# A change to a kernel

A Trainium2 kernel in raw Bass. Each change is traced through the code before it is run; then its result is given, and at the end why.

## The inputs

From the reference program:

~~~python
D_MODEL = 1024
BATCH = 1
SEQ = 256
DEPTH = 2
CHUNK = 64
GDN_HEADS = 8
GDN_DK = 128
GDN_DV = 128
GDN_CONV = 4
GDN_QK = GDN_HEADS * GDN_DK
GDN_V = GDN_HEADS * GDN_DV
GDN_IN = 2 * GDN_QK + 2 * GDN_V + 2 * GDN_HEADS
GDN_DT_MIN = 1e-3
GDN_DT_MAX = 1e-1
S5_GROUP = 16
S5_GROUPS = D_MODEL // S5_GROUP
S5_STATE = 64
S5_DT_MIN = 1e-3
S5_DT_MAX = 1e-1
D_FF = 11 * D_MODEL // 4
N_EXPERTS = 8
TOP_K = 2
D_FF_EXPERT = D_FF // 2
N_EVEN = (DEPTH + 1) // 2
N_ODD = DEPTH // 2
ALPHA = (2 * DEPTH) ** 0.25
BETA_INIT = (8 * DEPTH) ** -0.25
LN_EPS = 1e-5
NORM_EPS = 1e-6
DEPTH_2 = 1
PLE_DIM = 256
CONV_WIDTH = D_MODEL // 2
CONV_HEADS = 8
CONV_K = 3
SGU_WIDTH = D_MODEL // 2
SGU_HEADS = 8
SGU_HEAD_DIM = SGU_WIDTH // SGU_HEADS
CHUNK_2 = 128
MIX_WIDTH = CONV_WIDTH + SGU_WIDTH
IN_PROJ_WIDTH = 3 * CONV_WIDTH + 2 * SGU_WIDTH
N_GROUPS = 4
EXPERTS_PER_GROUP = 8
TOP_K_INNER = 2
D_EXPERT = D_MODEL // 2
EPS = 1e-6
_drawn_inputs = setup_inputs
def setup_inputs(seed=0):
    out = dict(first_inputs(seed))
    for name, value in second_inputs(seed + 1).items():
        if name != "x":
            out[name + "_2"] = value
    return out
def setup_inputs(seed=0):
    import zlib
    import numpy as np
    out = dict(_drawn_inputs(seed))
    spreads = {}
    factors = {'gdn_norm_g': 2.873,
     's5_lam_re': 8.0,
     's5_b_re': 3.083,
     's5_c_re': 3.142,
     'moe_b_router': 8.0,
     'g_sgu_2': 3.185,
     'b_group_2': 6.615,
     'b_router_2': 3.582,
     'g_ple_2': 7.891}
    for name, (base, spread) in spreads.items():
        noise = np.random.default_rng([zlib.crc32(name.encode()), seed]).standard_normal(out[name].shape)
        drawn = base * np.exp(spread * noise) if base else spread * noise
        out[name] = jnp.asarray(drawn.astype(out[name].dtype))
    for name, factor in factors.items():
        out[name] = (out[name] * factor).astype(out[name].dtype)
    return out
~~~

## The kernel

This version passes the check below. Parts that the changes do not touch are left out, as marked.

~~~python
from contextlib import ExitStack
from typing import NamedTuple
import numpy as np
import concourse.bass as bass
from concourse import mybir
F32 = mybir.dt.float32
F32R = mybir.dt.float32r
I32 = mybir.dt.int32
U32 = mybir.dt.uint32
ALU = mybir.AluOpType
ACT = mybir.ActivationFunctionType
AX = mybir.AxisListType
P = 128
SEQ, D = 256, 1024
HALVES, DC = SEQ // P, D // P
# ... lines 16 to 21 left out
PAIRS = S5_GROUPS // 2
STEP = 2
NSTEP = SEQ // STEP
FF_E = 1408
FF_BLOCKS = (4, 4, 3)
EXPERTS, SLOTS1 = 8, 128
# ... lines 28 to 34 left out
UNIT = 4096
# ... lines 36 to 45 left out
        self.sem, self.n = sem, 0
# ... lines 47 to 50 left out
def program(nc, I, out, upto="all"):
    ctx = ExitStack()
    with ctx:
# ... lines 54 to 56 left out
        def sem(name):
            if name not in sems:
                sems[name] = ctx.enter_context(nc.semaphore(name))
            return sems[name]
        xres = sb("xres", [P, HALVES, D])
        consts = sb("consts", [P, 2, P])
        ident, iota = consts[:, 0, :], consts[:, 1, :]
        front = sb("front", [P, UNIT])
        early = front[:, UNIT - 16 * P:].rearrange("p (i c) -> p i c", i=16)
        (cum, negm, blk, first64, last64, before, ones, upto_t, blk32, half_mask, lvl4, lvl5,
# ... lines 67 to 71 left out
        psum = ctx.enter_context(nc.psum_tensor("psum", [P, 8, 512], F32))
        bank = [psum[:, i, :] for i in range(8)]
# ... lines 74 to 107 left out
        s5_d = cs(DC)
        ln_cols = cs(2, DC)
        w_ln = cs(2, DC, EXPERTS)
        sums_ln = cs(2, EXPERTS)
        idx_u = sb("idx_u", [P, HALVES, 8], U32)
        w_r1, b_r1 = cs(DC, EXPERTS), cs(EXPERTS)
# ... lines 114 to 117 left out
        with nc.sbuf_tensor("sb_ring", [P, RING, UNIT], F32) as ring, \
                nc.sbuf_tensor("sb_xT", [P, DC, SEQ], F32) as xT, \
                nc.sbuf_tensor("sb_lnp", [P, 2, D], F32) as lnp, \
                nc.sbuf_tensor("sb_work", [P, WORK], F32) as work:
            pass
        ring_r = sb("ring_r", [P, RING, UNIT], F32R)
        xT_r = sb("xT_r", [P, DC, SEQ], F32R)
        lnp_r = sb("lnp_r", [P, 2, D], F32R)
        with nc.sbuf_tensor("sb_below_k0", [P, K0_AT], F32), \
                nc.sbuf_tensor("sb_k0_r", [P, D], F32R) as k0_r, \
                nc.sbuf_tensor("sb_below_ffn", [P, FFN_R_AT - K0_AT - D], F32), \
                nc.sbuf_tensor("sb_ffn_r", [P, 3 * D + 2 * SEQ], F32R) as ffn_r:
            pass
        with nc.sbuf_tensor("sb_below_gx", [P, GX_AT], F32), \
                nc.sbuf_tensor("sb_gx_r", [P, 4 * D], F32R) as gx_r, \
                nc.sbuf_tensor("sb_below_gw", [P, GW_AT - GX_AT - 4 * D], F32), \
                nc.sbuf_tensor("sb_gw_r", [P, 3, D], F32R) as gw_r:
# ... lines 135 to 162 left out
        with nc.sbuf_tensor("sb_spare", [P, UNIT], F32) as spare:
# ... lines 164 to 174 left out
        x1_high = xT_r.rearrange("p k t -> p (k t)").rearrange("p (h d) -> p h d", h=HALVES)
# ... lines 176 to 184 left out
        def phase_end(eng, n):
            eng.drain().then_inc(sem("phase_done"), 1)
            eng.wait_ge(sem("phase_done"), phase(n))
        def mm(o, lhsT, rhs, start=True, stop=True, **kw):
            return nc.tensor.matmul(o, lhsT, rhs, start=start, stop=stop, **kw)
        TSTAGE = {0: 0, 1: 1, 2: 2, 4: 3, 5: 4, 6: 5}
        D_S5IN, D_GLU, D_WIN2, D_WOUT2, D_PLE, D_END = 0, 8, 24, 44, 52, 60
        WOUT2_ORDER = ((0, 0), (0, 1), (1, 0), (1, 1), (0, 2), (0, 3), (1, 2), (1, 3))
        def dn_place(p):
            if p < D_GLU:
                return U_S5IN + p // 4, p % 4
            if p < D_WIN2:
                return U_GLU + (p - D_GLU) // 4, p % 4
# ... lines 198 to 203 left out
        def dn_columns(p):
            return p < D_GLU or D_WIN2 <= p < D_WIN2 + 12
        def dn_piece(tile, p):
            u, i = dn_place(p)
            if p < D_GLU:
# ... lines 209 to 211 left out
        def dn_buffer(p):
            t = s5_in_high if p < D_GLU else glu_high if p < D_WIN2 else mix_high if p < D_PLE else ple_high
            return t[:, p % 3, :].rearrange("p (k n) -> p k n", k=DC if dn_columns(p) else 2)
        def dn_high(act, p):
# ... lines 216 to 221 left out
            act.activation(dn_buffer(p), dn_piece(ring, p), ACT.Copy).then_inc(sem("dense_high"), 1)
        def dn_low(v, p):
            v.wait_ge(sem("dense_high"), p + 1)
            v.tensor_tensor(dn_piece(ring_r, p), dn_piece(ring, p), dn_buffer(p).bitcast(F32), ALU.subtract)\
             .then_inc(sem("dense_low"), 1)
# ... lines 227 to 295 left out
        def turn_half(pe, n, xn, h):
            for q in range(2):
                rows = max(m for m in ROWS_WRITTEN if m <= n)
                pe.wait_ge(sem("rows_normed"), rows_at(rows) + 2 * h + (q + 1 if rows < 4 else 2))
                for c in range(4):
                    ins = pe.transpose(turn_bank(n, h, q)[:, c * P:(c + 1) * P],
                                       xn[:, h, (4 * q + c) * P:(4 * q + c + 1) * P], ident)
                ins.then_inc(sem("turned"), 1)
        def turn_tensor(pe, n, xn):
            t = TSTAGE[n]
            for h in range(HALVES):
                if n > 0 or h > 0:
# ... lines 308 to 315 stand in the diff
                turn_half_evacuate(eng, n, gain, dst, h)
        def turn_half_evacuate(eng, n, gain, dst, h):
            t = TSTAGE[n]
            for q in range(2):
                eng.wait_ge(sem("turned"), 4 * t + 2 * h + q + 1)
                o = (xT if dst is None else dst)[:, 4 * q:4 * q + 4, h * P:(h + 1) * P]
                i = turn_bank(n, h, q)[:, :].rearrange("p (c t) -> p c t", c=4)
                if gain is None:
                    ins = eng.activation(o, i, ACT.Copy)
# ... lines 325 to 338 left out
        S = cw(HEADS, P)
# ... lines 340 to 373 left out
        def gd_high(act, s):
# ... lines 375 to 387 left out
            act.activation(gd_buffer(s), gd_piece(ring, s), ACT.Copy).then_inc(sem("gdn_high"), 1)
# ... lines 389 to 402 left out
        def head_sums(pe, e):
            pe.wait_ge(sem("sq_done"), e + 1)
            for h in range(HALVES):
                ins = mm(bank[7][:, 2 * HEADS * h + e:2 * HEADS * h + e + 1],
                         sq[e // HEADS][:, e % HEADS, h * P:(h + 1) * P], ones[:, 0:1])
            if e == 2 * HEADS - 1:
                ins.then_inc(sem("gates_ps"), 1)
        def awake(n, b):
            for _ in range(n):
                mm(bank[b][:, 0:P], ident, ident)
        def gdn_tensor(pe):
# ... lines 414 to 455 left out
            for G in range(NGRP):
# ... lines 457 to 461 left out
                for i in range(HD):
                    ins = pe.transpose(bank[4 + G % 2][:, i * P:(i + 1) * P], kT[:, h0 + i, h * P:(h + 1) * P], ident)
                ins.then_inc(sem("krows_ps"), 1)
                for i in range(HD):
                    ins = pe.transpose(bank[6 + G % 2][:, i * P:(i + 1) * P], vT[:, h0 + i, h * P:(h + 1) * P], ident)
                ins.then_inc(sem("vrows_ps"), 1)
            pe.wait_ge(sem("gates_vector"), 8)
            for G in range(NGRP):
# ... lines 470 to 477 left out
                for i in range(HD):
                    for r in CH:
                        mm(bank_own(3)[r, i, :], kbBo[:, HD * G + i, :], ident[:, r])
# ... lines 481 to 578 left out
            def turned_out(h):
                pe.wait_ge(sem("o_gated"), h + 1)
                for G in (2 * h, 2 * h + 1):
                    for i in range(HD):
                        ins = pe.transpose(bank[G][:, i * P:(i + 1) * P], o_rows[:, HD * G + i, :], ident)
# ... lines 584 to 598 left out
            awake(10, 4)
        def gdn_scalar(act):
            act.dma_start(conv_w, I["conv_w"]).then_inc(sem("first_loaded"), 16)
            act.wait_ge(sem("first_loaded"), 32)
            act.activation(gxh[:, :, :], xT[:, :, :], ACT.Copy).then_inc(sem("gdn_high"), 1)
# ... lines 604 to 638 left out
            for G in range(NGRP):
                act.wait_ge(sem("krows_ps"), G + 1)
                for i in range(HD):
                    h, e = G // 2, HD * (G % 2) + i
                    ins = act.activation(kd[:, HD * G + i, :], bank[4 + G % 2][:, i * P:(i + 1) * P], ACT.Copy,
                                         scale=kd_s[:, h, e:e + 1])
                ins.then_inc(sem("kd_done"), 1)
                act.wait_ge(sem("vrows_ps"), G + 1)
                for i in range(HD):
                    h, e = G // 2, HD * (G % 2) + i
                    ins = act.activation(vb[:, HD * G + i, :], bank[6 + G % 2][:, i * P:(i + 1) * P], ACT.Copy,
                                         scale=beta[:, h, e:e + 1])
# ... lines 651 to 654 left out
            for g in range(6 * NGRP):
# ... lines 656 to 658 left out
                act.activation(grp(Wo, g % NGRP), bank_own(g % 2), ACT.Copy).then_inc(sem("w_evac"), 1)
            for G in range(NGRP):
                act.wait_ge(sem("wt_ps"), G + 1)
                act.activation(grp(wT, G).rearrange("p i (c t) -> p c i t", c=2), wt_ps(G), ACT.Copy).then_inc(sem("wt_done"), 1)
# ... lines 663 to 682 left out
        def gdn_vector(v):
# ... lines 684 to 855 left out
            def x_low(h):
                for q in range(2):
                    o = (slice(None), slice(4 * q, 4 * q + 4), slice(h * P, (h + 1) * P))
                    v.wait_ge(sem("xT_ready"), 2 * h + q + 1)
                    v.tensor_tensor(xl[o], bank3(2 * h + q), xT_r[o].bitcast(F32), ALU.subtract).then_inc(sem("xl_ready"), 1)
# ... lines 861 to 885 left out
        k0 = fw(DC, P)
# ... lines 887 to 889 left out
        uT = fw(DC, SEQ)
        s5_hid = fw(DC, SEQ)
# ... lines 892 to 907 left out
        ff_silu = [s5_hid[:, 6 + i, :] for i in range(2)]
# ... lines 909 to 939 left out
        def ffn_tensor(pe):
            for s, (kind, b, c) in enumerate(FF_ORDER[:FF_LAST]):
# ... lines 942 to 955 left out
                else:
# ... lines 957 to 959 left out
                    for k in range(DC):
                        mm(o, wh_[:, k, :], xT_r[:, k, :], k == 0, False)
                        mm(o, wl_[:, k, :], xT_r[:, k, :], False, False)
# ... lines 963 to 979 left out
        def ffn_scalar(act):
            for s in range(FF_PIECES + 5):
                if s < FF_PIECES:
# ... lines 983 to 985 left out
                    act.activation(ff_buffer(s), ff_piece(ring, s), ACT.Copy).then_inc(sem("ffn_high"), 1)
# ... lines 987 to 993 left out
                if 0 <= s - 4 < FF_PIECES and FF_ORDER[s - 4][0] == "g":
# ... lines 995 to 999 left out
                    act.activation(ff_hh[:, f % 3, :], ff_silu[f % 2], ACT.Copy).then_inc(sem("ffn_hh"), 1)
# ... lines 1001 to 1006 left out
                if s == 8:
                    act.wait_ge(sem("s5_theta"), 1)
                    act.activation(sn, th, ACT.Sin).then_inc(sem("s5_polar"), 1)
                    act.activation(t0, th, ACT.Sin, scale=0.5).then_inc(sem("s5_polar"), 1)
# ... lines 1011 to 1014 left out
            turn_evacuate(act, 1, None, xT_r)
# ... lines 1016 to 1021 left out
        def ffn_vector(v):
# ... lines 1023 to 1038 left out
            for p in range(2):
                dn_low(v, D_S5IN + p)
# ... lines 1041 to 1047 left out
            for h in range(HALVES):
                for q in range(2):
                    o = (slice(None), slice(4 * q, 4 * q + 4), slice(h * P, (h + 1) * P))
                    v.wait_ge(sem("xT_ready"), 4 + 2 * h + q + 1)
                    v.tensor_tensor(s5_x_low[o], bank3(2 * h + q), xT_r[o].bitcast(F32), ALU.subtract)\
                     .then_inc(sem("xl_ready"), 1)
            dn_low(v, D_S5IN + 2)
# ... lines 1055 to 1060 left out
        def s5_prepare(v, s):
# ... lines 1062 to 1189 left out
                    turn(32, 16 * (i // 2), 16 * (i // 2) + 16, i % 2)
            if s == 49:
                square()
            for i in range(8):
                if s == (50, 52, 54, 56, 58, FF_PIECES + 5, FF_PIECES + 6, FF_PIECES + 7)[i]:
# ... lines 1195 to 1201 stand in the diff
        sums_T = work[:, SPLIT_AT:SPLIT_AT + DC * SEQ].rearrange("p (k t) -> p k t", k=DC)
        centred = work[:, XN_AT:XN_AT + 2 * D].rearrange("p (h d) -> p h d", h=HALVES)
        PQ = PAIRS // DC
        def s5_in():
            return psum[:, 2:2 + PQ, 0:2 * NSTEP].rearrange("p i (r t) -> p i r t", r=2)
        def own_step(pe):
            for q in range(DC):
                o = bank[6 + q // 4][:, (q % 4) * P:(q % 4 + 1) * P]
                def flat(t):
                    return t[:, PQ * q:PQ * (q + 1), :].rearrange("p a b -> p (a b)")
                mm(o, flat(bbar_r), flat(y0re), True, False)
# ... lines 1213 to 1219 stand in the diff
                dn_columns_tensor(pe, D_S5IN + c, bank[c % 2][:, 0:SEQ], xT_r, s5_x_low)
            def driven(q):
                pe.wait_ge(sem("s5_u_done"), q + 1)
                if q >= 1:
                    pe.wait_ge(sem("s5_pre"), q)
                for ri in range(2):
                    for s in range(STEP):
                        for i in range(PQ):
                            r = slice(32 * i, 32 * i + 32)
                            ins = mm(s5_in()[:, i, ri, :],
                                     bt[r, q, 2 * s + ri, :], uT[r, q, s::STEP], s == 0, s == STEP - 1)
                ins.then_inc(sem("s5_in_ps"), 1)
            def read_out(z):
# ... lines 1233 to 1241 stand in the diff
                    for i in range(PQ):
                        mm(yb[32 * i:32 * i + 32, :, 1], y0[:, PQ * z + i, :], hh[:, i, :], False, False, skip_group_check=True)
                    for i in range(PQ):
                        ins = mm(yb[32 * i:32 * i + 32, 1:, 0], y1[:, PQ * z + i, :], hh[:, i, 0:NSTEP - 1], False, True,
                                 skip_group_check=True)
                ins.then_inc(sem("s5_y_ps"), 1)
            projected(0)
            for q in range(3):
                projected(2 * q + 1)
# ... lines 1251 to 1265 stand in the diff
                    ins = pe.transpose(bank[2 * q + h][:, c * P:(c + 1) * P],
                                       xres[:, h, 512 * q + c * P:512 * q + (c + 1) * P], ident)
                ins.then_inc(sem("turned"), 1)
            def logits(h, q):
                pe.wait_ge(sem("xT_ready"), 4 * TSTAGE[2] + 2 * q + h + 1)
                for k in range(4 * q, 4 * q + 4):
                    ins = mm(bank[h][:, 0:EXPERTS], sums_T[:, k, h * P:(h + 1) * P], w_ln[:, 0, k, :], k == 0, k == DC - 1)
                if q == 1:
                    ins.then_inc(sem("logits_ps"), 1)
            def last_rows(h):
                t = slice(h * P, (h + 1) * P)
                for i in range(1, 4):
                    p = D_GLU + 12 + i
                    if h == 0:
                        pe.wait_ge(sem("dense_low"), p + 1)
                    wh_, wl_ = dn_buffer(p), dn_piece(ring_r, p)
                    for k in range(2):
                        kk = 2 * i + k
                        mm(bank[6 + h][:, :], xT_r[:, kk, t], wh_[:, k, :], False, False)
# ... lines 1285 to 1291 stand in the diff
                    dn_rows_tensor(pe, D_GLU + 4 * j + i, (bank[2 * j][:, :], bank[2 * j + 1][:, :]), xT_r, hid_low)
            last_rows(0)
            turned(0, 0)
            turned(1, 0)
            last_rows(1)
# ... lines 1297 to 1302 left out
            awake(6, 4)
        def s5_scalar(act):
            act.wait_ge(sem("xl_ready"), 8)
            load_norm(act, 2)
            for c in range(DC):
                if c + 3 < DC:
# ... lines 1309 to 1322 stand in the diff
                act.wait_ge(sem("dense_used"), D_GLU + (8, 14 + 2 * h)[j])
                if j > 0:
                    act.wait_ge(sem("glu_done"), h + 1)
                act.activation(glu_s[:, h, :], bank[4 * j + 2 + h][:, :], ACT.Sigmoid).then_inc(sem("glu_sig"), 1)
            def evacuated(h, q):
                act.wait_ge(sem("turned"), 4 * TSTAGE[2] + 2 * q + h + 1)
                act.activation(sums_T[:, 4 * q:4 * q + 4, h * P:(h + 1) * P], bank3(2 * q + h), ACT.Copy).then_inc(sem("xT_ready"), 1)
            for p in range(D_GLU + 8, D_GLU + 11):
# ... lines 1331 to 1333 left out
            for p in range(D_GLU + 11, D_WIN2):
# ... lines 1335 to 1345 left out
        def s5_vector(v):
            def turned_in(q):
                B = rotb[q % 2]
                v_re, v_im = s5_in()[:, :, 0, :], s5_in()[:, :, 1, :]
                cq, sq_ = cosT[:, PQ * q:PQ * (q + 1), :], sinT[:, PQ * q:PQ * (q + 1), :]
                v.wait_ge(sem("s5_in_ps"), q + 1)
                if q >= 2:
                    v.wait_ge(sem("s5_post"), q - 1)
# ... lines 1354 to 1360 stand in the diff
                v.tensor_tensor(B[:, 0], B[:, 0], B[:, 1], ALU.add)
                v.tensor_tensor(B[:, 2], B[:, 2], B[:, 3], ALU.subtract).then_inc(sem("s5_turned"), 1)
# ... lines 1363 to 1372 stand in the diff
                cq, sq_ = cosT[:, PQ * z:PQ * (z + 1), :], sinT[:, PQ * z:PQ * (z + 1), :]
                v.wait_ge(sem("s5_scan"), z + 1)
                if z >= 2:
                    v.wait_ge(sem("s5_y_ps"), z - 1)
                v.tensor_tensor(B[:, 4], B[:, 1], cq, ALU.mult)
                v.scalar_tensor_tensor(B[:, 5], B[:, 3], -1.0, sq_, ALU.mult, ALU.mult)
                v.tensor_tensor(B[:, 6], B[:, 1], sq_, ALU.mult)
                v.tensor_tensor(B[:, 7], B[:, 3], cq, ALU.mult).then_inc(sem("s5_post"), 1)
            dn_low(v, D_S5IN + 3)
            v.wait_ge(sem("router_loaded"), 80)
            for m in range(2):
                ins = v.tensor_tensor(w_ln[:, m, :, :], w_r1, bc(ln_cols[:, m, :], 2, EXPERTS), ALU.mult)
            ins.then_inc(sem("ln_scaled"), 1)
            for q in range(DC + 1):
                if q < DC:
                    turned_in(q)
# ... lines 1389 to 1398 stand in the diff
                    scanned(q - 1)
                if q == 2:
                    for i in range(2):
                        v.wait_ge(sem("k0_ps"), i + 1)
                        v.tensor_tensor(k0[:, 4 * i:4 * i + 4, :], bank[6 + i][:, :].rearrange("p (q c) -> p q c", q=4),
# ... lines 1404 to 1415 stand in the diff
            for p in range(D_GLU + 2, D_GLU + 11):
                dn_low(v, p)
            def summed(j, h):
                v.wait_ge(sem("glu_sig"), 2 * j + h + 1)
                v.tensor_tensor(glu_t, glu_s[:, h, :], bank[4 * j + h][:, :], ALU.mult).then_inc(sem("glu_done"), 1)
# ... lines 1421 to 1428 left out
            for h in range(HALVES):
                summed(0, h)
                moments(0, h)
                for p in ((D_GLU + 11, D_GLU + 12), (D_GLU + 13, D_GLU + 14, D_GLU + 15))[h]:
                    dn_low(v, p)
# ... lines 1434 to 1449 left out
                f = slice(512 * q, 512 * q + 512)
                v.scalar_tensor_tensor(xres[:, h, f], centred[:, h, f], rstd[:, h, :], lnp[:, 1, f], ALU.mult, ALU.add)\
                 .then_inc(sem("rows_normed"), 1)
        def hid_split(v, z):
# ... lines 1454 to 1465 stand in the diff
        sel = ew(HALVES, P)
        selg = ew(HALVES, P)
        selT = ew(SEQ)
        e_silu = [ew(512) for _ in range(2)]
# ... lines 1470 to 1485 left out
        mask1, comb1 = ew(HALVES, EXPERTS), ew(HALVES, EXPERTS)
        rank1 = ew(EXPERTS + 1, HALVES)
        gate1 = ew(EXPERTS + 1, HALVES)
# ... lines 1489 to 1492 left out
        def rank_tensor(pe, n, mask, ne):
            pe.wait_ge(sem("mask_ready"), 2 * n + 1)
            mm(bank[0][:, 0:ne], before, mask[:, 0, :])
            mm(bank[0][:, ne:2 * ne], ones, mask[:, 0, :], True, False)
            mm(bank[0][:, ne:2 * ne], before, mask[:, 1, :], False, True)
            mm(bank[1][:, 0:ne], ones, mask[:, 0, :], True, False)
            mm(bank[1][:, 0:ne], ones, mask[:, 1, :], False, True).then_inc(sem("rank_ps"), 1)
# ... lines 1500 to 1538 left out
        LAST_EXPERT = EXPERTS - 1
        def m1_pe_names(e):
# ... lines 1541 to 1543 left out
            if e == EXPERTS:
# ... lines 1545 to 1549 left out
        def m1_act_names(e):
# ... lines 1551 to 1553 left out
            if e == EXPERTS:
# ... lines 1555 to 1557 left out
        def m1_dve_names(e):
# ... lines 1559 to 1561 left out
            if e == EXPERTS:
# ... lines 1563 to 1566 left out
        def m1_counts(names_of):
            table, n = {}, 0
            for e in range(-1, EXPERTS + 1):
# ... lines 1570 to 1585 left out
        def split_high(act, e, i):
# ... lines 1587 to 1591 left out
            act.activation(wh[half_home(e, i)][:, 0:half_size(i)], half_raw(e, i), ACT.Copy).then_inc(sem("m1_high"), 1)
# ... lines 1593 to 1599 left out
        def moe1_tensor(pe):
            rank_tensor(pe, 0, mask1, EXPERTS)
# ... lines 1602 to 1610 left out
            def combine(last=False):
                for i in (0, 2, 1, 3) if last else range(4):
                    if last:
                        pe.wait_ge(dved, M1_DVE[EXPERTS, f"ol{i % 2}"])
# ... lines 1615 to 1636 left out
            def turn(e, b, o):
                pe.wait_ge(dved, M1_DVE[e, f"h{b}"])
                for c in range(FF_BLOCKS[b]):
                    ins = pe.transpose(o[:, c * P:(c + 1) * P], e_hid[:, c * P:(c + 1) * P], ident)
# ... lines 1641 to 1660 left out
            awake(16, 4)
# ... lines 1662 to 1665 left out
            for e in range(EXPERTS):
# ... lines 1667 to 1689 left out
                if even:
                    for o in range(2):
                        for h in range(HALVES):
                            ins = pe.transpose(bank[6][:, SEQ * o + P * h:SEQ * o + P * (h + 1)],
                                               sel_pair[:, h, P * o:P * (o + 1)].bitcast(F32), ident)
# ... lines 1695 to 1721 left out
        def moe1_scalar(act):
# ... lines 1723 to 1726 left out
            def gathered(e, i):
                act.wait_ge(ped, M1_PE[e, f"x{i}"])
                act.activation(xeh[:, 2 * i:2 * i + 2, :], pair_bank(i, e < 0).rearrange("p (k t) -> p k t", k=2), ACT.Copy)\
                   .then_inc(step, 1)
            def outputs(e):
                if e < EXPERTS:
                    act.wait_ge(ped, M1_PE[e - 1, "d2b"])
                for i in range(2):
                    if e == EXPERTS:
                        act.wait_ge(ped, M1_PE[LAST_EXPERT, ("d2a", "d2b")[i]])
                    act.activation(OUT_HIGH[(e - 1) % 2][:, 512 * i:512 * i + 512], bank[4 + i][:, :], ACT.Copy,
                                   scale=gate_slot[:, (e - 1) % 2:(e - 1) % 2 + 1]).then_inc(step, 1)
# ... lines 1739 to 1746 left out
            def turned(e, b):
                act.wait_ge(ped, M1_PE[e, f"t{b}"])
                act.activation(hth[:, b % 2, 0:FF_BLOCKS[b], :], bank3(6 if b == 0 else 7)[:, 0:FF_BLOCKS[b], :], ACT.Copy)\
                   .then_inc(step, 1)
            act.wait_ge(sem("logits_ps"), HALVES)
            for h in range(HALVES):
                act.wait_ge(sem("rows_normed"), rows_at(2) + 2 * h + 2)
                act.activation(x1_high[:, h, :], xres[:, h, :], ACT.Copy).then_inc(sem("rows_high"), 1)
# ... lines 1755 to 1759 left out
            for e in range(EXPERTS):
# ... lines 1761 to 1774 left out
                if even:
                    act.wait_ge(ped, M1_PE[e, "st"])
                    act.activation(selT_pair[:, :, :], bank[6][:, :].rearrange("p (o t) -> p o t", o=2), ACT.Copy).then_inc(step, 1)
                high(e, 16, 17)
                if even:
                    act.wait_ge(ped, M1_PE[e, "gs"])
                    act.activation(gate_slot, bank[2][:, 0:2], ACT.Copy).then_inc(step, 1)
# ... lines 1782 to 1801 left out
        def moe1_vector(v):
# ... lines 1803 to 1864 left out
            def weighted():
# ... lines 1866 to 1869 left out
                v.tensor_copy(gate1[:, 0:EXPERTS, :].rearrange("p e h -> p h e"), comb1[:, :, :]).then_inc(sem("mask_ready"), 1)
# ... lines 1871 to 1915 left out
            v.wait_ge(step, M1_DVE[EXPERTS, "c3"])
# ... lines 1917 to 2095 left out
        def moe2_scalar(act):
            act.wait_ge(sem("logits_ps"), 2 * HALVES)
            for h in range(HALVES):
                act.wait_ge(sem("rstd_ready"), 2 * 5 + h + 1)
                act.activation(x6_high[:, h, :], xres[:, h, :], ACT.Copy, scale=rstd[:, h, :]).then_inc(sem("rows_high"), 1)
# ... lines 2101 to 2107 left out
            def gathered(g, i):
                act.wait_ge(ped, M2_PE[g, f"x{i}"])
                for c in range(2):
                    q = 2 * i + c
                    ins = act.activation(xe_packs[q // 4][:, q % 4, :], packs_bank(i, g < 0)[:, 2 * P * c:2 * P * (c + 1)], ACT.Copy,
                                         scale=g_cols[:, 1, q:q + 1])
                ins.then_inc(step, 1)
            def outputs(g):
# ... lines 2116 to 2118 left out
                for i in range(2):
                    if g == PACKS:
                        act.wait_ge(ped, M2_PE[LAST_PACK, ("d1", "d3")[i]])
                    act.activation(out_even[:, 0, 512 * i:512 * i + 512], bank[4 + i][:, :], ACT.Copy,
                                   scale=gate_slot[:, (g - 1) % 2:(g - 1) % 2 + 1]).then_inc(step, 1)
# ... lines 2124 to 2128 left out
            for g in range(PACKS):
# ... lines 2130 to 2136 left out
                if even:
                    act.wait_ge(ped, M2_PE[g, "st"])
                    act.activation(selT_packs[:, :, :], bank[3][:, :].rearrange("p (o t) -> p o t", o=2), ACT.Copy).then_inc(step, 1)
                    act.wait_ge(ped, M2_PE[g, "gs"])
                    act.activation(gate_slot, bank[6][:, 0:2], ACT.Copy).then_inc(step, 1)
# ... lines 2142 to 2308 left out
        def overflow_scalar(act, n):
            nb = len(OVER_BLOCKS[n])
            step = sem(f"over_step{n}")
            with act.If(over_flag(act, n) == 1):
                with act.Fori(0, OVER_EXPERTS[n]) as it:
# ... lines 2314 to 2320 left out
                    act.activation(selT, bank[3][:, 0:SEQ], ACT.Copy).then_inc(step, 1)
# ... lines 2322 to 2382 left out
        def x2_round(act, n):
            t = TSTAGE[n]
            for h in range(HALVES):
                for q in range(2):
                    o = (slice(None), slice(4 * q, 4 * q + 4), slice(h * P, (h + 1) * P))
                    act.wait_ge(sem("xT_ready"), 4 * t + 2 * h + q + 1)
                    act.activation(xT_r[o], x2_whole[o], ACT.Copy).then_inc(sem("x_rounded"), 1)
        def x2_split(v, n, *halves):
            m = 0 if n == 4 else 1
            for h in halves or range(HALVES):
                for q in range(2):
                    o = (slice(None), slice(4 * q, 4 * q + 4), slice(h * P, (h + 1) * P))
                    v.wait_ge(sem("x_rounded"), 10 * m + 2 * h + q + 1)
                    v.tensor_tensor(x2_low[o], x2_whole[o], xT_r[o].bitcast(F32), ALU.subtract).then_inc(sem("x_split"), 1)
# ... lines 2397 to 2481 left out
        def mix2_scalar(act):
            mix2_loads(act)
            for c in range(NC2):
# ... lines 2485 to 2488 left out
                act.activation(cT[:, c, :], bank[c // 2][:, SEQ * (c % 2):SEQ * (c % 2) + SEQ], ACT.Copy).then_inc(sem("c_done"), 1)
            for p in range(D_WIN2 + 7, D_WIN2 + 17):
                dn_high(act, p)
            for c in range(NC2):
                act.wait_ge(sem("conv2_done"), c + 1)
                act.activation(y2_high[:, c, :], ycT[:, c, :], ACT.Copy).then_inc(sem("x_rounded"), 1)
            dn_high(act, D_WIN2 + 17)
            dn_high(act, D_WIN2 + 18)
            for j in range(2):
                for h in range(HALVES):
                    act.wait_ge(sem("dense_used"), D_WIN2 + 16 + 4 * j)
                    act.activation((ug, vg)[j][:, h, :], bank[6 + h if j == 0 else h][:, :], ACT.Gelu_apprx_tanh,
                                   scale=rstd[:, h, :]).then_inc(sem("gelu2_done"), 1)
# ... lines 2502 to 2509 left out
            for h in range(HALVES):
                act.wait_ge(sem("ys_ps"), h + 1)
                act.activation(y2_high[:, NC2:, h * P:(h + 1) * P], bank3(h), ACT.Copy).then_inc(sem("x_rounded"), 1)
# ... lines 2513 to 2515 left out
        def mix2_vector(v):
# ... lines 2517 to 2519 left out
            for h in range(HALVES):
                v.wait_ge(sem("rstd_ready"), 2 * 4 + h + 1)
                v.tensor_scalar(r_diag[:, h, :], ident, rstd[:, h, :], None, ALU.mult).then_inc(sem("mix2_operand"), 1)
# ... lines 2523 to 2525 left out
            for p in range(D_WIN2 + 4, D_WIN2 + 8):
                dn_low(v, p)
# ... lines 2528 to 2531 left out
            for c in range(NC2):
                dn_low(v, D_WIN2 + 8 + c)
# ... lines 2534 to 2540 left out
            for c in range(NC2):
                dn_low(v, D_WIN2 + 12 + c)
# ... lines 2543 to 2550 left out
            dn_low(v, D_WIN2 + 16)
# ... lines 2552 to 2554 left out
            for p in (D_WIN2 + 17, D_WIN2 + 18, D_WIN2 + 19, D_WOUT2, D_WOUT2 + 1):
                dn_low(v, p)
# ... lines 2557 to 2566 left out
            dn_low(v, D_WOUT2 + 2)
# ... lines 2568 to 2572 left out
            for p in range(D_WOUT2 + 3, D_WOUT2 + 6):
                dn_low(v, p)
# ... lines 2575 to 2578 left out
            for p in range(D_WOUT2 + 6, D_PLE):
                dn_low(v, p)
# ... lines 2581 to 2611 left out
        def emb_scalar(act, j, h):
            act.wait_ge(sem("side_ps"), 1 + 2 * j + h + 1)
            act.activation(emb[:, h, 512 * j:512 * j + 512], bank[4 + h][:, :], ACT.Copy).then_inc(sem("side_kept"), 1)
# ... lines 2615 to 2617 left out
        def sums_tensor(pe):
            for i in QUARTERS:
                pe.wait_ge(sem("m2_dve"), M2_DVE[PACKS, f"c{i}"])
                for c in range(4):
                    ins = pe.transpose(combine_bank(i)[:, c * P:(c + 1) * P],
                                       xres[:, i // 2, 512 * (i % 2) + c * P:512 * (i % 2) + (c + 1) * P], ident)
                ins.then_inc(sem("turned"), 1)
            awake(12, 0)
# ... lines 2626 to 2630 left out
        def sums_round(act):
            for m, i in enumerate(QUARTERS):
                act.wait_ge(sem("xT_ready"), 4 * TSTAGE[6] + m + 1)
                act.activation(quarter(xT_r, i), quarter(ple_whole, i), ACT.Copy).then_inc(sem("x_rounded"), 1)
        def sums_split(v):
            for m, i in enumerate(QUARTERS):
                v.wait_ge(sem("x_rounded"), 10 + m + 1)
                v.tensor_tensor(quarter(ple_low, i), quarter(ple_whole, i), quarter(xT_r, i).bitcast(F32), ALU.subtract)\
                 .then_inc(sem("x_split"), 1)
        def ple_tensor(pe):
            pe.wait_ge(sem("x_split"), 14)
            for j in range(2):
                for i in range(4):
                    dn_rows_tensor(pe, D_PLE + 4 * j + i, (bank[4 + 2 * j][:, :], bank[5 + 2 * j][:, :]), xT_r, ple_low)
        def ple_scalar(act):
# ... lines 2646 to 2650 left out
            for i in range(4):
# ... lines 2652 to 2654 left out
                act.activation(ple_g, bank[4 + i][:, :], ACT.Sigmoid, scale=rstd[:, i % 2, :]).then_inc(sem("ple_sig"), 1)
            norm_scalar(act, 7)
        def ple_vector(v):
            v.wait_ge(sem("dense_low"), D_PLE + 2)
            dn_low(v, D_PLE + 2)
            for h in range(HALVES):
                row_sums(v, 6, xres, h)
            for p in range(D_PLE + 3, D_END):
                dn_low(v, p)
# ... lines 2664 to 2678 left out
        def _(sp):
# ... lines 2680 to 2684 left out
            def released(u):
# ... lines 2686 to 2698 left out
                elif u < U_MOE1:
                    sp.wait_ge(sem("dense_used"), D_GLU + 4 * (u - U_GLU + 1))
# ... lines 2701 to 2715 left out
            for name, dst in (("w_ba", w_ba), ("a_log", a_log), ("dt_bias", dt_bias),
                              ("norm_g", norm_g), ("consts", consts[:, :, :]), ("early", early[:, :, :]), ("x_rows", xres[:, :, :]),
                              ("g_cols", g_cols), ("conv2_w", conv2_w), ("b_sp", b_sp), ("s5_d", s5_d)):
                sp.dma_start(dst, I[name]).then_inc(sem("small_loaded"), 16)
            load_norm(sp, 0)
            for name, dst in (("w_r1", w_r1), ("b_r1", b_r1), ("w_r2", w_r2), ("b_r2", b_r2), ("ln_cols", ln_cols)):
# ... lines 2722 to 2727 left out
            if LAST >= 2:
                for u in range(U_FFN, U_S5IN):
                    e, i = divmod(u - U_FFN, 9)
                    if u == U_FFN + RING:
                        sp.wait_ge(sem("phase_done"), phase(1))
# ... lines 2733 to 2752 left out
            if LAST >= 4:
# ... lines 2754 to 2762 left out
                for e in range(EXPERTS):
# ... lines 2764 to 2773 left out
            if LAST >= 5:
                dense_phase(U_WIN2, 5)
                dense_phase(U_WOUT2, 2)
                sp.wait_ge(sem("phase_done"), phase(4))
# ... lines 2778 to 2808 left out
                sp.dma_start(out[h], src[:, h, :]).then_inc(sem("stored"), 16)
            sp.wait_ge(sem("stored"), 16 * STORES)
        @block.tensor
        def _(pe):
# ... lines 2813 to 2818 stand in the diff
                awake(16, 4)
                turn_tensor(pe, 1, xres)
            if LAST >= 3:
                s5_tensor(pe)
            if LAST >= 4:
                moe1_tensor(pe)
                overflow_tensor(pe, 0)
                awake(24, 0)
# ... lines 2827 to 2829 left out
                awake(10, 0)
                phase_end(pe, 4)
            if LAST >= 5:
                mix2_tensor(pe)
            if LAST >= 6:
                moe2_tensor(pe)
                sums_tensor(pe)
            if LAST >= 7:
                ple_tensor(pe)
# ... lines 2839 to 2845 stand in the diff
                s5_scalar(act)
            if LAST >= 4:
                moe1_scalar(act)
                overflow_scalar(act, 0)
                for p in range(D_WIN2, D_WIN2 + 3):
# ... lines 2851 to 2853 left out
                phase_end(act, 4)
# ... lines 2855 to 2866 left out
        def _(v):
            gdn_vector(v)
            phase_end(v, 1)
# ... lines 2870 to 2873 left out
            if LAST >= 4:
# ... lines 2875 to 2882 left out
                phase_end(v, 4)
# ... lines 2884 to 2892 left out
        def _(g):
            gdn_gpsimd(g)
            phase_end(g, 1)
            if LAST >= 4:
                for p in range(D_WIN2, D_WIN2 + 3):
                    dn_low(g, p)
                x2_split(g, 4, 0)
                phase_end(g, 4)
            if LAST >= 6:
                for p in range(D_PLE, D_PLE + 2):
                    dn_low(g, p)
# ... lines 2904 to 2908 left out
    I = {name: nc.dram_tensor(name, a.shape, F32, kind="ExternalInput").ap() for name, a in arrays.items()}
# ... lines 2910 to 2913 left out
def constants():
# ... lines 2915 to 2923 left out
    half = np.zeros((P, P))
    half[:, 0] = (np.arange(P) // S5_CH) % 2 == 0
    half[:, 1] = (np.arange(P) // S5_CH) % 2 == 1
    early = [same & (k <= m), np.concatenate([own(np.where(k <= m, 0.0, NEG)), own(k == m)], axis=1), same,
             (k < CHUNK) & (m >= 0), (k >= CHUNK) & (m >= 0), k < m, (k >= 0) & (m >= 0), k <= m,
             k // 32 == m // 32, half] + levels[4:] + levels[:4]
    return [np.ascontiguousarray(np.stack([np.asarray(a, np.float32) for a in t], axis=1))
            for t in ([k == m, m + 0 * k], early)]
def layouts(inp):
# ... lines 2933 to 2954 left out
    A["s5_d"] = chunkcols(inp["s5_d"][0])
# ... lines 2956 to 2974 left out
    A["w_r1"], A["b_r1"] = kchunks(inp["moe_w_router"][0]), rep(inp["moe_b_router"][0])
# ... lines 2976 to 3006 left out
    exps = [blocks(inp["moe_w1"][0, e], inp["moe_w3"][0, e], inp["moe_w2"][0, e]) for e in range(EXPERTS)]
# ... lines 3008 to 3015 left out
~~~

## The check

Each version is built for the chip and then run in the instruction-level simulator with its race detector on. The run must end, and the outputs must be finite and agree with the reference within bounds. A version can fail by a data race, a semaphore race, a deadlock, NaN or inf, wrong values, a read of memory that it has not written, or a refusal by the build. The simulator fills memory that was never written with NaN and refuses most reads of bytes that still belong to an earlier tile.

## Change 1, to the kernel above

~~~diff
--- before.py
+++ after.py
@@ -308,8 +308,6 @@
                     turn_half(pe, n, xn, h)
             pe.wait_ge(sem("xT_ready"), 4 * (t + 1))
             if n in (0, 1):
-                if n == 0:
-                    awake(8, 4)
                 pe.wait_ge(sem("xl_ready"), 4 * (n + 1))
         def turn_evacuate(eng, n, gain, dst=None):
             for h in range(HALVES):
@@ -1195,7 +1193,7 @@
                     turn(64, 32 * (i // 2 % 2), 32 * (i // 2 % 2) + 32, i % 2, PAIRS // 2 * (i // 4), PAIRS // 2)
         ft = Carver(work, s5_tmp_at, WORK)
         rotb = [ft(8, PAIRS // DC, NSTEP) for _ in range(2)]
-        s5_y = [spare[:, 3 * D + SEQ * i:3 * D + SEQ * (i + 1)] for i in range(2)]
+        s5_ud = [spare[:, 3 * D + SEQ * i:3 * D + SEQ * (i + 1)] for i in range(2)]
         GLU_AT = 26112
         glu_s = work[:, GLU_AT:GLU_AT + D].rearrange("p (h n) -> p h n", h=HALVES)
         glu_t = work[:, GLU_AT + D:GLU_AT + D + 512]
@@ -1213,7 +1211,18 @@
                 ins = mm(o, flat(bbar_i), flat(y0im), False, True)
                 if q % 4 == 3:
                     ins.then_inc(sem("k0_ps"), 1)
+        ADDED = 3
+        def s5_sums():
+            return [bank[b][:, :].rearrange("p (i t) -> p i t", i=PQ) for b in range(2)]
         def s5_tensor(pe):
+            def added(q):
+                pe.wait_ge(sem("s5_pre"), q + 1)
+                pe.wait_ge(sem("s5_scan"), q)
+                for half in range(2):
+                    for k in range(2):
+                        ins = mm(bank[half][:, :], ident, rotb[q % 2][:, 2 * half + k, :, :].rearrange("p i t -> p (i t)"),
+                                 k == 0, k == 1)
+                ins.then_inc(sem("s5_turned"), 1)
             def projected(c):
                 if c >= 2:
                     pe.wait_ge(sem("s5_u_done"), c - 1)
@@ -1233,9 +1242,11 @@
                 if z == 0:
                     pe.wait_ge(sem("k0_done"), 2)
                 if z >= 2:
-                    pe.wait_ge(sem("s5_y_done"), z - 1)
+                    pe.wait_ge(sem("s5_gelu"), 2 * (z - 1))
+                pe.wait_ge(sem("s5_skip"), z + 1)
                 yb = bank[6 + z % 2][:, 0:SEQ].rearrange("p (n s) -> p n s", s=STEP)
-                mm(yb[:, :, 0], k0[:, z, :], uT[:, z, 0::STEP], True, False, skip_group_check=True)
+                mm(bank[6 + z % 2][:, 0:SEQ], ident, s5_ud[z % 2], True, False, skip_group_check=True)
+                mm(yb[:, :, 0], k0[:, z, :], uT[:, z, 0::STEP], False, False, skip_group_check=True)
                 pe.wait_ge(sem("s5_post"), z + 1)
                 for part, (y0, y1) in enumerate(((y0re, y1re), (y0re, y1re), (y0im, y1im), (y0im, y1im))):
                     hh = rotb[z % 2][:, 4 + part, :, :]
@@ -1251,15 +1262,20 @@
                 driven(q)
                 projected(2 * q + 2)
             projected(DC - 1)
-            for q in range(3, DC):
+            pe.wait_ge(sem("s5_u_done"), DC)
+            for q in range(ADDED, DC):
                 driven(q)
                 read_out(q - 3)
+                if q > ADDED:
+                    added(q - 1)
             pe.wait_ge(sem("ln_scaled"), 1)
             for m in range(2):
                 for k in range(DC):
-                    mm(bank[0][:, EXPERTS * m:EXPERTS * (m + 1)], ones, w_ln[:, m, k, :], k == 0, k == DC - 1)
-            for z in range(DC - 3, DC):
-                read_out(z)
+                    mm(bank[6][:, SEQ + EXPERTS * m:SEQ + EXPERTS * (m + 1)], ones, w_ln[:, m, k, :], k == 0, k == DC - 1)
+            read_out(DC - 3)
+            added(DC - 1)
+            read_out(DC - 2)
+            read_out(DC - 1)
             def turned(h, q):
                 pe.wait_ge(sem("glu_summed"), 2 * q + h + 1)
                 for c in range(4):
@@ -1285,7 +1301,7 @@
                         mm(bank[6 + h][:, :], hid_low[:, kk, t], wh_[:, k, :], False, False)
                         ins = mm(bank[6 + h][:, :], xT_r[:, kk, t], wl_[:, k, :], False, kk == DC - 1)
                 ins.then_inc(sem("dense_used"), 1 + h)
-            pe.wait_ge(sem("s5_y_done"), DC)
+            pe.wait_ge(sem("hid_split"), DC - 2)
             for j in range(4):
                 for i in range(4 if j < 3 else 1):
                     pe.wait_ge(sem("hid_split"), 2 * i + 2)
@@ -1309,14 +1325,21 @@
                     dn_high(act, D_S5IN + c + 3)
                 act.wait_ge(sem("dense_used"), D_S5IN + c + 1)
                 act.activation(uT[:, c, :], bank[c % 2][:, 0:SEQ], ACT.Copy).then_inc(sem("s5_u_done"), 1)
+            def skipped(z):
+                act.activation(s5_ud[z % 2], uT[:, z, :], ACT.Copy, scale=s5_d[:, z:z + 1]).then_inc(sem("s5_skip"), 1)
+            act.wait_ge(sem("s5_u_done"), DC)
+            skipped(0)
+            skipped(1)
             for q in range(DC):
                 if q == DC - 1:
                     act.wait_ge(sem("s5_in_ps"), DC)
                     for i in range(3):
                         dn_high(act, D_GLU + i)
-                act.wait_ge(sem("s5_y_done"), q + 1)
-                act.activation(xT_r[:, q, :], s5_y[q % 2], ACT.Gelu).then_inc(sem("s5_gelu"), 1)
-                act.activation(s5_hid[:, q, :], s5_y[q % 2], ACT.Gelu).then_inc(sem("s5_gelu"), 1)
+                act.wait_ge(sem("s5_y_ps"), q + 1)
+                act.activation(xT_r[:, q, :], bank[6 + q % 2][:, 0:SEQ], ACT.Gelu).then_inc(sem("s5_gelu"), 1)
+                act.activation(s5_hid[:, q, :], bank[6 + q % 2][:, 0:SEQ], ACT.Gelu).then_inc(sem("s5_gelu"), 1)
+                if q + 2 < DC:
+                    skipped(q + 2)
             for p in range(D_GLU + 3, D_GLU + 8):
                 dn_high(act, p)
             def gate(j, h):
@@ -1354,7 +1377,11 @@
                 v.tensor_tensor(B[:, 0], v_re, cq, ALU.mult)
                 v.tensor_tensor(B[:, 1], v_im, sq_, ALU.mult)
                 v.tensor_tensor(B[:, 2], v_im, cq, ALU.mult)
-                v.tensor_tensor(B[:, 3], v_re, sq_, ALU.mult).then_inc(sem("s5_pre"), 1)
+                if q < ADDED:
+                    ins = v.tensor_tensor(B[:, 3], v_re, sq_, ALU.mult)
+                else:
+                    ins = v.scalar_tensor_tensor(B[:, 3], v_re, -1.0, sq_, ALU.mult, ALU.mult)
+                ins.then_inc(sem("s5_pre"), 1)
             def summed(z):
                 B = rotb[z % 2]
                 v.wait_ge(sem("s5_pre"), z + 1)
@@ -1363,10 +1390,11 @@
             def scanned(z):
                 B = rotb[z % 2]
                 v.wait_ge(sem("s5_turned"), z + 1)
+                s_re, s_im = (B[:, 0], B[:, 2]) if z < ADDED else s5_sums()
                 for i in range(PQ):
                     dec = decay2[:, PQ * z + i:PQ * z + i + 1].to_broadcast([P, NSTEP])
-                    v.tensor_tensor_scan(B[:, 1, i, :], dec, B[:, 0, i, :], 0.0, ALU.mult, ALU.add)
-                    ins = v.tensor_tensor_scan(B[:, 3, i, :], dec, B[:, 2, i, :], 0.0, ALU.mult, ALU.add)
+                    v.tensor_tensor_scan(B[:, 1, i, :], dec, s_re[:, i, :], 0.0, ALU.mult, ALU.add)
+                    ins = v.tensor_tensor_scan(B[:, 3, i, :], dec, s_im[:, i, :], 0.0, ALU.mult, ALU.add)
                 ins.then_inc(sem("s5_scan"), 1)
             def turned_out(z):
                 B = rotb[z % 2]
@@ -1389,10 +1417,8 @@
                 for c in (2 * q + 4, 2 * q + 5):
                     if c < DC:
                         dn_low(v, D_S5IN + c)
-                if q >= 1:
+                if 1 <= q <= ADDED:
                     summed(q - 1)
-                if q >= 3:
-                    s5_out(v, q - 3)
                 if q >= 4:
                     hid_split(v, q - 4)
                 if q >= 1:
@@ -1404,12 +1430,11 @@
                                         bc(blk32, 1, 4), ALU.mult).then_inc(sem("k0_done"), 1)
                 if q >= 1:
                     turned_out(q - 1)
-            s5_out(v, DC - 2)
+            dn_low(v, D_GLU)
+            v.wait_ge(sem("s5_y_ps"), DC - 2)
+            v.tensor_scalar(sums_ln[:, 0, :], bank[6][:, SEQ:SEQ + EXPERTS], -1.0, None, ALU.mult)
+            v.tensor_tensor(sums_ln[:, 1, :], bank[6][:, SEQ + EXPERTS:SEQ + 2 * EXPERTS], b_r1, ALU.add)
             hid_split(v, DC - 3)
-            dn_low(v, D_GLU)
-            v.tensor_scalar(sums_ln[:, 0, :], bank[0][:, 0:EXPERTS], -1.0, None, ALU.mult)
-            v.tensor_tensor(sums_ln[:, 1, :], bank[0][:, EXPERTS:2 * EXPERTS], b_r1, ALU.add)
-            s5_out(v, DC - 1)
             hid_split(v, DC - 2)
             dn_low(v, D_GLU + 1)
             hid_split(v, DC - 1)
@@ -1454,12 +1479,6 @@
             v.wait_ge(sem("s5_gelu"), 2 * z + 2)
             v.tensor_tensor(hid_low[:, z, :], s5_hid[:, z, :], xT_r[:, z, :].bitcast(F32), ALU.subtract)\
              .then_inc(sem("hid_split"), 1)
-        def s5_out(v, z):
-            v.wait_ge(sem("s5_y_ps"), z + 1)
-            if z >= 2:
-                v.wait_ge(sem("s5_gelu"), 2 * (z - 1))
-            v.scalar_tensor_tensor(s5_y[z % 2], uT[:, z, :], s5_d[:, z:z + 1], bank[6 + z % 2][:, 0:SEQ], ALU.mult, ALU.add)\
-             .then_inc(sem("s5_y_done"), 1)
         ew = Carver(work, 0, WORK)
         xeT = ew(DC, P)
         assert ew.at == SEL_AT
@@ -2813,6 +2832,7 @@
             gdn_tensor(pe)
             turn_tensor(pe, 0, xres)
             phase_end(pe, 1)
+            awake(8, 4)
             if LAST >= 2:
                 ffn_tensor(pe)
                 own_step(pe)
@@ -2839,7 +2859,7 @@
         @block.scalar
         def _(act):
             gdn_scalar(act)
-            phase_end(act, 1)
+            act.drain().then_inc(sem("phase_done"), 1)
             if LAST >= 2:
                 ffn_scalar(act)
             if LAST >= 3:
~~~

### Trace

1. Hunks in order.
- a. `awake(8, 4)` leaves `turn_tensor` (bank 4).
- b. `s5_y` becomes `s5_ud`, on the same bytes of `spare`.
- c. New `s5_sums` (banks 0, 1) and `added(q)` on TensorE: waits on `s5_pre` and `s5_scan`, increments `s5_turned`.
- d. `read_out` waits on `s5_gelu` and `s5_skip`, and seeds bank 6+z%2 with `ident` × `s5_ud`.
- e. TensorE loop: wait `s5_u_done` 8, calls of `added`, `w_ln` sums move from bank 0 to bank 6 columns 256..271.
- f. The wait `s5_y_done` 8 becomes `hid_split` 6.
- g. ScalarE: `skipped(z)` writes `s5_ud`; Gelu reads banks 6 and 7 after `s5_y_ps`.
- h. `B[:, 3]` is negated for q ≥ 3.
- i. The scans read banks 0, 1 for z ≥ 3.
- j. `summed` runs only for q ≤ 3; the `s5_out` calls go.
- k. VectorE tail: `sums_ln` is read from bank 6 after `s5_y_ps` 6.
- l. `s5_out` is deleted.
- m. `awake(8, 4)` follows `phase_end(pe, 1)`.
- n. ScalarE drains and increments `phase_done` without waiting.

2. Shapes (c). PAIRS = 32, PQ = 4, NSTEP = 128. The moving operand is [128, 512] fp32 in SBUF and the output fills one bank. Each bank takes start on k = 0 and stop on k = 1. Bank 0 = B0 + B1. Bank 1 = B2 + (−v_re·sin), which equals the old `subtract`. The `scalar_tensor_tensor` and the scans each take one PSUM tensor input, which is legal.

3. `s5_turned`. `summed(0..2)` gives 1..3 from VectorE, and `added(3..7)` gives 4..8 from TensorE. Can the two sources cross? `added(3)` waits `s5_scan` ≥ 3, and `scanned(2)` itself waits `s5_turned` ≥ 3. The third increment therefore precedes the fourth. `added` is called at q = 4..7 for 3..6, then `added(DC - 1)`: five calls, total 8.

4. Banks 0, 1. The last projected copies are covered by `pe.wait_ge(sem("s5_u_done"), DC)`. `added(q)` overwrites what `scanned(q-1)` read, and `s5_scan` ≥ q covers it. `scanned(z)` overwrites B1 and B3 after `added(z)` read them, ordered by `s5_turned` z+1. `turned_in(q)` rewrites B0..B3 after `s5_post` q−1, which follows `scanned(q-2)`. These hazards close.

5. Deadlock. TensorE at trip q runs `driven(q)` (needs `s5_pre` q), `read_out(q-3)` (needs `s5_post` q−2, `s5_gelu` 2(q−4), `s5_skip` q−2), then `added(q-1)` (needs `s5_pre` q, `s5_scan` q−1). VectorE at trip q runs `turned_in(q)`, `hid_split(q-4)` (needs `s5_gelu` 2q−6, from `read_out(q-4)` at TensorE trip q−1), `scanned(q-1)` (needs `added(q-1)` at TensorE trip q), then `turned_out(q-1)` (needs `s5_y_ps` q−2, from `read_out(q-3)`).
- q = 4: `added(3)` needs `scanned(2)` from VectorE trip 3, which depends on nothing later.
- q = 7: `added(6)` needs `scanned(5)` from trip 6.
- Tail: `read_out(5)` needs `s5_post` 6 (trip 6). `added(7)` needs `s5_pre` 8 and `s5_scan` 7 (trip 7). `read_out(6)` needs `s5_post` 7, and `read_out(7)` needs `s5_post` 8 (trip 8, after `s5_y_ps` 6).
- ScalarE at q = 7 runs `dn_high` first; the waits inside it are left out.
No cycle shows in the printed lines.

6. `s5_ud`. `skipped(0)` and `skipped(1)` follow `act.wait_ge(sem("s5_u_done"), DC)`, so `uT` is complete. `skipped(q+2)` overwrites the slot that `read_out(q)` read, after `s5_y_ps` q+1. The Trainium skill, TensorE: Matmul & The Clock Gate, states that matmuls finish in program order, so that increment covers the seed matmul. `s5_skip` reaches z+1 before each read. The old first write of these bytes was on VectorE after `s5_y_ps` 1; it is now earlier, and earlier users of `spare` are left out.

7. Accumulation in `read_out`. The seed matmul with start writes columns 0..255 on all partitions, and every later matmul adds. Reuse of the bank by `read_out(z)` waits `s5_gelu` 2(z−1), which is both Gelus of z−2. For z = 0, 1, `k0_done` 2 covers the reads of k0. The value equals the old `u·d + y`.

8. The moved sums (e). They write bank 6 with no wait but `ln_scaled`. Which group last used bank 6? In the loop, q = 7 runs `read_out(4)` into bank 6 + 0 = 6, then `added(6)`, then the sums. `read_out(4)` increments `s5_y_ps` to 5, and ScalarE at q = 4 then reads `bank[6][:, 0:SEQ]` twice. What TensorE has waited for before the sums:
- `read_out(4)`: `s5_gelu` 6, which is the Gelus of z = 0..2.
- `added(6)`: `s5_pre` 7 and `s5_scan` 6. `scanned(5)` runs in VectorE trip 6 after `hid_split(2)`, which implies `s5_gelu` 6 only.
- `driven(7)`: `s5_pre` 7, from `turned_in(6)`, which is earlier still.
- `ln_scaled`: set before the VectorE loop.
The Gelus of z = 4 need `s5_gelu` 10, first awaited in `read_out(6)`, after the sums. So 16 matmuls write columns 256..271 of bank 6 on all 128 partitions while ScalarE may read columns 0..255 of the same bank. The Trainium skill, PSUM — Partial Sum Buffer, states that a TensorE write and a ScalarE read on one bank and quadrant collide even on disjoint columns. Nothing orders this pair: a bank conflict. The start flag clears bits only, so the data of group 4 would survive apart from the collision.

9. The moved reads (k). `v.wait_ge(sem("s5_y_ps"), DC - 2)` is met by `read_out(5)`, issued after the sums, so the sums are complete. Are the reads clear of other users of bank 6? They follow `turned_out(7)`, and `turned_out(6)` gave `s5_post` 7 a trip earlier. `read_out(6)` writes bank 6 after `s5_gelu` 10 and `s5_skip` 7, and from its third matmul on also after `s5_post` 7, none of which comes after the `sums_ln` reads. TensorE writes, and then the ScalarE Gelus of z = 6, are unordered against the VectorE reads of columns 256..271. This is a second conflict on bank 6, later than that of step 8. The start of `read_out(6)` leaves the data in those columns intact.

10. Hunk f. `hid_split` increments come from z = 0..4 in the loop, then from `DC - 3` = 5, the sixth. It follows `scanned(7)` and the `sums_ln` reads on VectorE, so banks 0 and 1 are free for j = 0. j = 0, i = 3 waits `hid_split` 8, which implies `s5_gelu` 16 before j = 3 writes banks 6 and 7.

11. Hunks a, m, n. `awake(8, 4)` now runs after the phase barrier, and later matmuls into bank 4 follow it in order. ScalarE still increments `phase_done`, so the count is unchanged, but it enters `ffn_scalar` without the barrier. Its first writes go to `ff_buffer(s)`; the waits before them (lines 983 to 985) and the placement of that buffer are left out.

12. Weighing. Values, counts and operands close in steps 2 to 7. Steps 8 and 9 show unordered accesses by different engines to bank 6, with no semaphore chain between them on any schedule; step 8 is met first. The bytes are disjoint, so the verdict depends on the detector judging by bank. Step 11 could add an earlier race of the same class but is undecided. The forecast is a data race, a PSUM bank conflict on bank 6.

Verdict before the run: it fails with a data race (chance of passing: 30 in 100).

### Result

The version failed with a data race.

~~~text
PsumBankConflict: PSUM bank conflict (core 0): Activation READ(psum) and the earlier PE WRITE(psum) both use PSUM bank 6, partitions 0-31, and nothing orders them: the earlier instruction is PE instruction #3497 and engine Activation is only synchronized with PE instructions through #3488.
Prior Instruction I-4690 :  PE Matmult out=[dt.float32@psum_set+3328:[[4096, 128], [1, 8]]] in=[dt.float32@sb_front_set+732:[[4096, 128], [1, 8]], dt.float32@sb_front_set+2816:[[4096, 128], [1, 128]]] start_tensor_calc=False stop_tensor_calc=False tile_size=(128, 128) tile_position=(0, 0) 
Current Instruction I-10989 : ACT Activation wait:S[s5_y_ps]>=5 out=[dt.float32r@sb_xT_r_set+1024:[[2048, 128], [1, 256]]] in=[dt.float32@psum_set+3072:[[4096, 128], [1, 256]], 0, 1, 0] func=ActivationFunctionType.Gelu  update:S[s5_gelu]++1
~~~

## Trying a fix

Step 8 found this: PE #3497, a `w_ln` matmul into bank 6, and the z = 4 Gelu (`s5_y_ps` >= 5), with Activation synchronized only through PE #3488. Step 9's VectorE reads share the cause. A repair needs a bank idle until those reads finish: bank 2, after `s5_pre` 8.

~~~diff
--- before.py
+++ after.py
@@ -1269,10 +1269,10 @@
                 if q > ADDED:
                     added(q - 1)
+            read_out(DC - 3)
+            added(DC - 1)
             pe.wait_ge(sem("ln_scaled"), 1)
             for m in range(2):
                 for k in range(DC):
-                    mm(bank[6][:, SEQ + EXPERTS * m:SEQ + EXPERTS * (m + 1)], ones, w_ln[:, m, k, :], k == 0, k == DC - 1)
-            read_out(DC - 3)
-            added(DC - 1)
+                    mm(bank[2][:, EXPERTS * m:EXPERTS * (m + 1)], ones, w_ln[:, m, k, :], k == 0, k == DC - 1)
             read_out(DC - 2)
             read_out(DC - 1)
@@ -1432,7 +1432,7 @@
                     turned_out(q - 1)
             dn_low(v, D_GLU)
-            v.wait_ge(sem("s5_y_ps"), DC - 2)
-            v.tensor_scalar(sums_ln[:, 0, :], bank[6][:, SEQ:SEQ + EXPERTS], -1.0, None, ALU.mult)
-            v.tensor_tensor(sums_ln[:, 1, :], bank[6][:, SEQ + EXPERTS:SEQ + 2 * EXPERTS], b_r1, ALU.add)
+            v.wait_ge(sem("s5_y_ps"), DC - 1)
+            v.tensor_scalar(sums_ln[:, 0, :], bank[2][:, 0:EXPERTS], -1.0, None, ALU.mult)
+            v.tensor_tensor(sums_ln[:, 1, :], bank[2][:, EXPERTS:2 * EXPERTS], b_r1, ALU.add)
             hid_split(v, DC - 3)
             hid_split(v, DC - 2)
~~~

`added(DC - 1)` waits for `s5_pre` 8, so `turned_in(7)` has finished reading bank 2. `s5_y_ps` 7 follows the sums, and `read_out(6)` needs nothing from the VectorE tail, so no cycle arises. GLU writes bank 2 at j = 1, after `hid_split` 8, which follows the reads. Counts are unchanged. The remaining risk is a fault after this point that the first one hid, perhaps from left-out reuse of `spare` or the removed ScalarE barrier. Chance of passing: 77 in 100.

The patched version passed the check.

The run bears out the cause and the patch; the patched version was not run on a chip. The patch cures the fault: the `w_ln` sums and the VectorE reads of them leave bank 6, and every other hunk stays. It gives up issuing the `w_ln` sums before `read_out(5)` and `added(7)`. The reads' wait for `s5_y_ps` 7 adds no real order, since `dn_low(v, D_GLU)` already needs ScalarE past it. For the same reason the try was wrong that the VectorE reads of step 9 shared the cause: they were ordered already. Nor did a repair need another bank: sums in bank 6 issued after a wait for `s5_gelu` 10 would also be ordered in the printed lines. Hunks a, m and n were not tested alone.

## Why change 1 failed

The rule comes from the Trainium skill, PSUM — Partial Sum Buffer, and the message agrees: two engines on one bank and quadrant need ordering, even on disjoint columns. Before the change the sums used bank 0, idle once the projected copies were done, and Gelu read `s5_y` in SBUF.

On a chip, overlap in time would raise `PSUM_COLLISION` (status 1004) and corrupt the reads, per that page; not run.

The trace in hindsight. Step 8 decided it, and the message settles the doubt of step 12: the detector judges by bank and quadrant, not by bytes. The second conflict, claimed in step 9 and repeated in step 12, does not exist. Before the `sums_ln` reads, `dn_low(v, D_GLU)` waits for `dense_high` 9. ScalarE gives that count in its trip q = 7, after both Gelus of z = 6, and these wait for `s5_y_ps` 7 from `read_out(6)`. The reads therefore follow both the writes of `read_out(6)` and those Gelus. Steps 5, 6 and 11 rested partly on left-out lines: the waits in `dn_high`, earlier users of `spare`, and the waits before `ff_buffer(s)`. The patched version keeps that code, so the simulator finds no fault there.

To carry over. When a small matmul output moves into spare columns of a PSUM bank, or a reader moves from SBUF to PSUM, list every engine that touches that bank and quadrant at that point and find the semaphore chain for each pair. Disjoint columns do not separate them.
